# A change to a kernel

A Trainium2 kernel in raw Bass. Each change is traced through the code before it is run; then its result is given, and at the end why.

## The inputs

From the reference program:

~~~python
D_MODEL = 1024
BATCH = 1
SEQ = 512
DEPTH = 2
N_MIXERS = 2
HEAD_DIM = 64
A_Q_HEADS = 12
A_KV_HEADS = 4
A_GROUP = A_Q_HEADS // A_KV_HEADS
WINDOW = 128
BLOCK = 128
SPAN = BLOCK + 2 * WINDOW
B_HEADS = 12
GRID_W = 64
NB_ROWS_MAX = 8
NB_COLS = 16
MEM_HEADS = 4
MEM_LEN = 256
N_BUCKETS = 32
MAX_DISTANCE = 128
D_FF = -(-8 * D_MODEL // (3 * 256)) * 256
RMS_EPS = 1e-6
A_IN = (A_Q_HEADS + 2 * A_KV_HEADS + MEM_HEADS) * HEAD_DIM
B_IN = (3 * B_HEADS + MEM_HEADS) * HEAD_DIM
MIX_WIDTH = (A_Q_HEADS + MEM_HEADS) * HEAD_DIM
NEG = -1e30
DEPTH_2 = 1
CHUNK = 64
RWKV_HEAD_DIM = 64
RWKV_WIDTH = D_MODEL
RWKV_HEADS = RWKV_WIDTH // RWKV_HEAD_DIM
CONV_WIDTH = D_MODEL
CONV_KERNEL = 31
DECAY_LORA = D_MODEL // 16
A_LORA = D_MODEL // 16
V_LORA = D_MODEL // 32
G_LORA = D_MODEL // 8
D_FF_2 = -(-8 * D_MODEL // (3 * 256)) * 256
N_IN_COLS = 3 * RWKV_WIDTH + 2 * CONV_WIDTH + 2 * D_MODEL
LN_EPS = 1e-5
GN_EPS = 64e-5
_drawn_inputs = setup_inputs
def setup_inputs(seed=0):
    out = dict(first_inputs(seed))
    for name, value in second_inputs(seed + 1).items():
        if name != "x":
            out[name + "_2"] = value
    return out
def setup_inputs(seed=0):
    import zlib
    import numpy as np
    out = dict(_drawn_inputs(seed))
    spreads = {}
    factors = {'sink_a': 8.0,
     'post_ffn_norm_2': 3.04,
     'decay_w1_2': 3.373,
     'decay_w2_2': 3.676,
     'gn_w_2': 4.063,
     'gn_b_2': 48.262,
     'conv_b_2': 8.0,
     'conv_ln_b_2': 36.916,
     'conv_ln_w_2': 5.798}
    for name, (base, spread) in spreads.items():
        noise = np.random.default_rng([zlib.crc32(name.encode()), seed]).standard_normal(out[name].shape)
        drawn = base * np.exp(spread * noise) if base else spread * noise
        out[name] = __import__('jax').numpy.asarray(drawn.astype(out[name].dtype))
    for name, factor in factors.items():
        out[name] = (out[name] * factor).astype(out[name].dtype)
    return out
~~~

## The kernel

This version passes the check below. Parts that the changes do not touch are left out, as marked.

~~~python
import numpy as np
import concourse.bass as bass
from concourse import mybir
from contextlib import ExitStack
P = 128
D = 1024
KD = D // P
TOK = 512
NT = TOK // P
HD = 64
HEADS = 12
MEM = 256
# ... lines 13 to 16 left out
C = 64
NC = TOK // C
TAPS = 31
EPS_RMS, EPS_LN, EPS_GN = 1e-6, 1e-5, 64e-5
# ... lines 21 to 33 left out
V_DW = 32
N_VEC = 64
# ... lines 36 to 49 stand in the diff
    n = -rel
    half, exact = 16, 8
    far = np.maximum(np.abs(n), 1).astype(np.float32)
# ... lines 53 to 86 left out
M_STRICT, M_INCL, M_UP, M_LOW, M_EYE = 0, 1, 2, 3, 9
class Panel:
    def __init__(self, src, kc, scale=None, split=False):
        self.src, self.kc, self.scale, self.split = src, kc, scale, split
class Linear:
    def __init__(self, name, version, per_group):
        self.name, self.version, self.per_group = name, version, per_group
        self.panels = []
def build(nc, t, out, scratch):
# ... lines 96 to 99 left out
    with ctx:
# ... lines 101 to 104 left out
        sg = Signals()
        base = 16512
        cursor = [base]
        def at(name, shape, offset, dt=f32):
            return nc.alloc_sbuf_tensor_at(name, shape, dt, offset=offset)
        def take(name, shape, dt=f32):
            n = 4 * int(np.prod(shape[1:]))
            o = cursor[0]
# ... lines 113 to 126 stand in the diff
        row_sum = take("row_sum", [P, 2, 8])
        decay_end = take("decay_end", [P, KD, NC])
# ... lines 129 to 134 left out
        lora_g = at("lora_g", [P, TOK], o + 6144)
        cursor[0] = o + 8192
        x_off = cursor[0]
        x_res = take("x_res", [P, KD, TOK])
# ... lines 139 to 141 left out
        h_off = cursor[0]
        h_hi = take("h_hi", [P, KD, TOK], f32r)
        h_lo = take("h_lo", [P, KD, TOK], f32r)
        h_sq = at("h_sq", [P, KD, TOK], h_off + 16384)
        h_out = at("h_out", [P, KD, TOK], h_off)
# ... lines 147 to 152 left out
        hid = at("hid", [P, 2, TOK], ffo + 4096)
# ... lines 154 to 167 left out
        pre_sq = at("pre_sq", [P, KD, TOK], big + 2 * unit)
# ... lines 169 to 177 left out
        mem_sq = at("mem_sq", [P, KD, MEM], big + 2 * unit + 8192)
        mem_t = at("mem_t", [P, KD, MEM], big + 3 * unit)
        u_r, u_k, u_v, u_w, u_kk, u_b = (at(f"u_{n}", [P, KD, TOK], big + i * unit)
                                         for i, n in enumerate(("r", "k", "v", "w", "kk", "b")))
# ... lines 182 to 192 left out
        wk["xx"] = at("wk_xx", [P, RH, C], big + 3 * unit + 8192)
        state = at("state", [P, KD, 2 * HD], big + 3 * unit + 12288)
# ... lines 195 to 201 stand in the diff
        lora_t = [u_b[:, 4 + i, :] for i in range(2)]
        end = max(ro, ffo + 8192, so + 12288 + 3072 + 2048)
        assert end <= nc.sbuf_usable_end, (end, nc.sbuf_usable_end)
        ps = ctx.enter_context(nc.psum_tensor("ps", [P, 8, 512], f32))
        def vec(name, c, i=0):
            v = (V0[name] + i) * KD + c
            return vecs[:, v:v + 1]
# ... lines 209 to 212 left out
        def linear(name, version, per_group=1):
# ... lines 214 to 270 left out
        L = {}
# ... lines 272 to 284 left out
        used, hi_done, lo_done = sg["panel_used"], sg["w_hi_ready"], sg["w_lo_ready"]
        loaded = [sg[f"raw_loaded{i}"] for i in range(4)]
        bank_free = [sg[f"bank_free{i}"] for i in range(4)]
# ... lines 288 to 341 left out
        loaded_at, count = [], [0] * 4
# ... lines 343 to 346 left out
        def freed(eng, g):
            eng.wait_ge(bank_free[g % 4], g // 4 + 1)
# ... lines 349 to 358 left out
        def side(block):
            return slice(64 * block, 64 * block + 64)
# ... lines 361 to 400 left out
        tmp_flat = [at(f"tmpf{i}", [P, TOK], h_off + 2112 * i)[:, :] for i in range(10)]
        out_s = at("out_s", [P, NT, D], big)
        conv_steps = [(c, s) for c0 in range(0, KD, 2) for s in range(TAPS) for c in (c0, c0 + 1)]
        T_GATE = KD * 5
# ... lines 405 to 414 left out
        def _(sp):
# ... lines 416 to 419 left out
            for p, pan in enumerate(panels):
# ... lines 421 to 434 left out
                dst = raw[:, p % 4, 0:pan.kc, :]
                if pan.split:
                    sp.dma_start(dst[:, :, 0:64], pan.src[0]).then_inc(loaded[p % 4], 16)
# ... lines 438 to 447 stand in the diff
            def split_lo(upto):
# ... lines 449 to 597 left out
        def _(act):
# ... lines 599 to 601 left out
            def link(ins):
                own[0] += 1
                ins.then_inc(sg["act_own"], 1)
                act.wait_ge(sg["act_own"], own[0])
# ... lines 606 to 626 left out
            def copy_out(name, dst, scale=1.0):
                for i, b in groups(name):
                    nc.scalar.activation(dst(i), ps[:, b, 0:dst(i).free_size()], ACT.Copy,
                                         scale=scale).then_inc(bank_free[b], 1)
            def squares(src, dst, ready, count, width=TOK):
                for c in range(KD):
# ... lines 633 to 642 stand in the diff
                    nc.scalar.activation(h_hi[:, c, 0:width], src[:, c, 0:width], ACT.Copy,
                                         scale=(gain(c) if gain else 1.0)).then_inc(hh, 1)
                n["t"] += KD
            n["t"] = 0
            def prenorm(version, x_count, gain):
                squares(x_res, pre_sq, sg["x_new"], x_count)
                std()
                act.wait_ge(used, last_reader[version - 1])
                high(version, h_sq, gain)
            def prenorm_late(version, x_count, gain, name):
                act.wait_ge(used, last_reader[version - 1])
                for c in range(KD):
                    act.wait_ge(sg["x_new"], x_count + c + 1)
# ... lines 656 to 671 stand in the diff
                    if i % 2 == 0:
# ... lines 673 to 723 left out
            def values(name, width=TOK):
                def turned(c):
# ... lines 726 to 731 left out
                    else:
                        dst = vtok[:, 0:NT, c0:c0 + P] if name == "v0" else mv[:, int(name[2]), :, c0:c0 + P]
                        last = nc.scalar.activation(dst, ps[:, bank, 0:width], ACT.Copy)
                    last.then_inc(sg["v_placed"], 1)
                for c, b in groups(name):
                    nc.scalar.activation(v_chunk[c % 2][:, 0:width], ps[:, b, 0:width], ACT.Copy).then_inc(bank_free[b], 1)
# ... lines 738 to 746 stand in the diff
            for dst, src in vec_loads:
                act.dma_start(dst, src).then_inc(sg["vec_loaded"], 16)
            act.dma_start(x_in[:, :, :], t["x"][0].rearrange("(n p) d -> p n d", p=P)).then_inc(sg["x_loaded"], 16)
            act.dma_start(hot_s[:, :], t["bucket_hot"]).then_inc(sg["bucket_loaded"], 16)
            act.dma_start(table_s[:, :], t["t5_table"]).then_inc(sg["bucket_loaded"], 16)
# ... lines 752 to 759 stand in the diff
            values("mv0", MEM)
            act.wait_ge(used, last_reader[0])
            for c in range(KD):
                nc.scalar.activation(h_hi[:, c, 0:MEM], mem_t[:, c, :], ACT.Copy,
                                     scale=vec("norm_mem", c, 1)).then_inc(hh, 1)
# ... lines 765 to 796 left out
            for i, b in groups("conv_in"):
                if i % 2 == 0:
# ... lines 799 to 801 left out
                    nc.scalar.activation(gate_t[c % 2], ps[:, b, :], ACT.Sigmoid).then_inc(bank_free[b], 1)
            for i, b in groups("z"):
                if i >= 2:
                    act.wait_ge(sg[f"z_out{i % 2}"], 16 * (i // 2))
                nc.scalar.activation(z_t[i % 2], ps[:, b, :], ACT.Sigmoid).then_inc(bank_free[b], 1)
            for i, b in groups("rkv"):
# ... lines 808 to 815 stand in the diff
                                     bias=vec("conv_ln_b_2", c)).then_inc(sg["t_ready"], 1)
            act.wait_ge(used, last_reader[8])
# ... lines 818 to 824 left out
            for c in range(KD + 1):
                if c < KD:
                    nc.scalar.activation(u_kk[:, c, :], u_k[:, c, :], ACT.Copy, scale=vec("k_k_2", c))
                    if c >= 2:
                        act.wait_ge(sg["kk_sums"], c - 1)
                    nc.scalar.activation(tmp_flat[1 + 2 * (c % 2)], u_k[:, c, :], ACT.Square, scale=vec("k_k_2", c)
                                         ).then_inc(sg["kk_sq"], 1)
# ... lines 832 to 839 stand in the diff
                nc.scalar.activation(u_b[:, c, :], ps[:, 6 + c % 2, :], ACT.Sigmoid,
                                     bias=vec("a_0_2", c)).then_inc(sg["a_ready"], 1)
                act.wait_ge(sg["pre_w"], c + 1)
                nc.scalar.activation(u_w[:, c, :], ps[:, 2 + c % 2, :], ACT.Sigmoid,
                                     bias=vec("decay_w0_2", c)).then_inc(sg["w_sig"], 1)
# ... lines 845 to 857 left out
            for m, (kind, i) in enumerate(products):
# ... lines 859 to 866 left out
                for dst, src in parts(kind, 1, i, bank):
                    ins = nc.scalar.activation(dst, src, ACT.Copy)
                ins.then_inc(bank_out[bank], 1)
            for c in range(KD + 3):
# ... lines 871 to 879 stand in the diff
            act.wait_ge(used, last_reader[10])
            high(11, u_kk)
            evac_squares("out2", u_r, u_k)
# ... lines 883 to 922 stand in the diff
                    a, hi, lo = src[:, c, 0:width], h_hi[:, c, 0:width].bitcast(f32), h_lo[:, c, 0:width]
                    if gain:
                        nc.vector.scalar_tensor_tensor(lo, a, gain(c), hi, ALU.mult, ALU.subtract).then_inc(hl, 1)
                    else:
                        nc.vector.tensor_tensor(lo, a, hi, ALU.subtract).then_inc(hl, 1)
            def low_of_chunk(version, src, gain, c):
                dve.wait_ge(hh, KD * version + c + 1)
                nc.vector.scalar_tensor_tensor(h_lo[:, c, :], src[:, c, :], gain(c), h_hi[:, c, :].bitcast(f32),
                                               ALU.mult, ALU.subtract).then_inc(hl, 1)
# ... lines 932 to 950 stand in the diff
                spread()
                for c in range(KD + 1):
                    if c < KD:
# ... lines 954 to 957 left out
                        nc.vector.tensor_tensor(o, a, b, ALU.mult).then_inc(sg["t_ready"], 1)
# ... lines 959 to 966 stand in the diff
                n["copies"] = n.get("copies", 0) + 1
                dve.wait_ge(sg["r_copied"], n["copies"])
                l = L["gu" + tag]
                def low_of(f):
                    dve.wait_ge(sg["hid_hi_ready"], n["hid"] + f + 1)
# ... lines 972 to 990 left out
            def attention(layer):
# ... lines 992 to 1026 left out
                        output(i // 8 - 2)
                output(6)
# ... lines 1029 to 1034 stand in the diff
                dve.wait_ge(sg["load_t"], c + 2)
                nc.vector.tensor_copy(memT[:, c, :], ps[:, 4 + (c + 1) % 4, 0:MEM]).then_inc(sg["mem_t_copied"], 1)
            for c in range(KD):
                dve.wait_ge(sg["load_t"], c + 10)
                nc.vector.tensor_copy(x_res[:, c, :], ps[:, 4 + (c + 9) % 4, :]).then_inc(sg["x_new"], 1)
# ... lines 1040 to 1043 left out
            v = V0["k_a_2"] * KD
            nc.vector.tensor_scalar(omu[:, 3, :], vecs[:, v:v + KD], -1.0, 1.0, ALU.mult, ALU.add
# ... lines 1046 to 1060 stand in the diff
                                        ).then_inc(sg["t_ready"], 1)
            low(0, mem_t, lambda c: vec("norm_mem", c, 0), MEM)
# ... lines 1063 to 1116 left out
            for i in range(3 * KD):
                which, c = i // KD, i % KD
                g = L["rkv"].g0 + i
                u = (u_r, u_k, u_v)[which]
                dve.wait_ge(sg["rkv_own_part"], i + 1)
                nc.vector.scalar_tensor_tensor(u[:, c, 1:TOK], ps[:, g % 4, 0:TOK - 1], vec("mu_rkv_2", c, which),
# ... lines 1123 to 1143 stand in the diff
                                        ).then_inc(sg["conv_scaled"], 1)
            low(9, u_w)
            for c in range(KD):
                g = L["conv_out"].g0 + c
                dve.wait_ge(used, L["conv_out"].p0 + c + 1)
# ... lines 1149 to 1151 left out
                nc.vector.tensor_tensor(z_t[c % 2], ps[:, g % 4, :], gate_t[c % 2], ALU.mult).then_inc(bank_free[g % 4], 1)
            nc.vector.memset(w2_wide[64:128, :], 0.0)
            nc.vector.memset(a2_wide[0:64, :], 0.0)
            for i in (0, 2):
                ins = nc.vector.memset(tmp[i][:, :, 0:1], 1.0)
# ... lines 1157 to 1166 stand in the diff
                    a, b = tmp_flat[6 + c % 2], tmp_flat[8 + c % 2]
                    link(nc.vector.tensor_scalar(a, u_b[:, c, :], vec("k_a_2", c), omu[:, 3, c:c + 1], ALU.mult, ALU.add))
# ... lines 1169 to 1198 left out
            for m, (kind, i) in enumerate(products):
                banks = (2 * (m % 4), 2 * (m % 4) + 1)
                for half in range(2):
# ... lines 1202 to 1230 left out
                    else:
                        for dst, src in parts(kind, 0, i, bank):
                            ins = nc.vector.tensor_copy(dst, src)
                    ins.then_inc(bank_out[bank], 1)
            product_out(dve, "ys", NC - 1)
            for c in range(KD + 4):
                if c < KD:
                    dve.wait_ge(sg["y_sums"], c + 1)
# ... lines 1239 to 1258 stand in the diff
                g = L["rwkv_out"].g0 + c
                dve.wait_ge(used, L["rwkv_out"].p0 + c + 1)
                nc.vector.tensor_tensor(u_kk[:, c, :], ps[:, g % 4, :], u_kk[:, c, :], ALU.mult
                                        ).then_inc(bank_free[g % 4], 1)
                freed(dve, g)
# ... lines 1264 to 1307 stand in the diff
                    if g >= 4:
                        freed(pe, g - 4)
                    for q in range(l.per_group):
                        p = l.p0 + i * l.per_group + q
                        pan = panels[p]
                        pe.wait_ge(hi_done, p + 1)
                        pe.wait_ge(lo_done, p + 1)
                        wh, wl = w_hi[p % 2], w_lo[p % 2]
                        for k in range(pan.kc):
                            if l.version is not None:
                                if i == 0:
                                    pe.wait_ge(hh, KD * l.version + k + 1)
                                    pe.wait_ge(hl, KD * l.version + k + 1)
                                ah, al = h_hi[:, k, 0:width], h_lo[:, k, 0:width]
                            else:
                                f = q * 11 + k
                                if i == 0:
                                    pe.wait_ge(sg["hid_hi_ready"], n["hid"] + f + 1)
                                    pe.wait_ge(sg["hid_lo_ready"], n["hid"] + f + 1)
                                ah, al = hid_hi[:, f, :], hid_lo[:, f, :]
                            first, end = q == 0 and k == 0, q == l.per_group - 1 and k == pan.kc - 1
# ... lines 1329 to 1335 stand in the diff
                for g in range(L[name].g0 + L[name].groups - 4, L[name].g0 + L[name].groups):
                    freed(pe, g)
            def attention(layer):
# ... lines 1339 to 1385 left out
                            to_channels(k // 8 - 1)
# ... lines 1387 to 1394 stand in the diff
            def values(name, width=TOK):
                l = L[name]
                def turn(c):
# ... lines 1398 to 1401 left out
                    for w, (w0, m) in enumerate(V_WINDOWS[name]):
                        last = nc.tensor.transpose(ps[0:m, bank + w // 4, (w % 4) * P:(w % 4 + 1) * P],
                                                   v_chunk[c % 2][:, w0:w0 + m], ident[:, :])
# ... lines 1405 to 1411 stand in the diff
            last.then_inc(sg["load_t"], 1)
# ... lines 1413 to 1432 left out
            pe.wait_ge(sg["x_new"], KD)
# ... lines 1434 to 1442 stand in the diff
            prenorm()
            project("q0")
# ... lines 1445 to 1461 left out
            project("lora")
# ... lines 1463 to 1484 stand in the diff
                        pe.wait_ge(sg["a_ready"], c - 1)
# ... lines 1486 to 1502 left out
            for m, (kind, i) in enumerate(products):
                banks = (2 * (m % 4), 2 * (m % 4) + 1)
                for half in range(2):
# ... lines 1506 to 1557 left out
                    else:
# ... lines 1559 to 1580 left out
                        else:
# ... lines 1582 to 1584 left out
                            for h in range(RH):
                                c, e = h // 2, h % 2
                                dst = ps[side(e), bank, c * C:(c + 1) * C]
# ... lines 1588 to 1593 left out
            for m in range(len(products) - 4, len(products)):
# ... lines 1595 to 1633 stand in the diff
         "decay_w1_2", "decay_w2_2", "a_0_2", "a_1_2", "a_2_2", "g_1_2", "g_2_2", "k_k_2", "k_a_2", "r_k_2",
         "gn_w_2", "gn_b_2", "w_rwkv_out_2", "conv_dw_2", "conv_b_2", "conv_ln_w_2", "conv_ln_b_2",
# ... lines 1636 to 1661 left out
~~~

## The check

Each version is built for the chip and then run in the instruction-level simulator with its race detector on. The run must end, and the outputs must be finite and agree with the reference within bounds. A version can fail by a data race, a semaphore race, a deadlock, NaN or inf, wrong values, a read of memory that it has not written, or a refusal by the build. The simulator fills memory that was never written with NaN and refuses most reads of bytes that still belong to an earlier tile. The race detector takes semaphore waits and drains, with what follows from them, as order. Queue order serves between TensorE's matmuls and transposes, except in the row-tile case below; on another engine it does not order a compute instruction's write after an earlier compute instruction's read, whatever the distance. It also counts as data races, when nothing orders them, two engines on one PSUM bank and 32-partition quadrant, reads included; two matmuls from different row tiles of one tiling mode into one bank and quadrant; and two Pool instructions in which different Q7 cores both read or both write the same 16 partitions, the cores being counted from each operand's start partition. A wait on an engine's compute instruction covers its earlier compute instructions. Most reads of SBUF or PSUM bytes last written under another tensor's name are refused, padding included.

## Change 1, to the kernel above

~~~diff
--- before.py
+++ after.py
@@ -36,14 +36,6 @@
 def constants():
     c = {}
     c["ident"] = np.eye(P, dtype=np.float32)
-    e = np.zeros((P, NT, NT), np.float32)
-    for j in range(NT):
-        e[:, j, j] = 1.0
-    c["quarter_sum"] = e
-    s = np.zeros((NT, NT, P), np.float32)
-    for j in range(NT):
-        s[j, j, :] = 1.0
-    c["quarter_spread"] = s
     half = np.arange(P) // HD
     c["head_ones"] = (half[:, None] == half[None, :]).astype(np.float32)
     rel = np.arange(-255, 257)
@@ -113,14 +105,15 @@
             cursor[0] = o + (n + 31) // 32 * 32
             return at(name, shape, o, dt)
         ident = take("ident", [P, P])
-        quarter_sum = take("quarter_sum", [P, NT, NT])
-        quarter_spread = take("quarter_spread", [NT, NT, P])
         head_ones = take("head_ones", [P, P])
         masks = take("masks", [P, 10, C])
         vecs = take("vecs", [P, N_VEC * KD])
         omu = take("omu", [P, 4, KD])
         sinks = take("sinks", [P, HEADS])
-        q4 = take("q4", [NT, 3, P])
+        ones_col = take("ones_col", [P, 8])
+        eps = take("eps", [P, 8])
+        tok_stat = take("tok_stat", [P, 2, 8])
+        head_stat = take("head_stat", [P, 2, 2, 8])
         spread_off = cursor[0]
         spread_s = take("spread_s", [P, TOK])
         row_max = take("row_max", [P, 4])
@@ -195,7 +188,6 @@
         tmp = [at(f"tmp{i}", [P, NC, C + 1], h_off + 2112 * i) for i in range(10)]
         starts = at("starts", [P, TOK], h_off + 2112 * 10)
         w2_wide = at("w2_wide", [P, D], h_off + 2112 * 10 + 2048)
-        norms = at("norms", [P, 2, TOK], h_off + 2112 * 10 + 2048 + 4096)
         g2 = at("g2", [P, D], o_mem)
         gate_t = [u_b[:, i, :] for i in range(2)]
         z_t = [u_b[:, 2 + i, :] for i in range(2)]
@@ -438,10 +430,12 @@
                     sp.dma_start(dst[:, :, 64:128], pan.src[1]).then_inc(loaded[p % 4], 16)
                 else:
                     sp.dma_start(dst, pan.src).then_inc(loaded[p % 4], 16)
-            for i in range(NT):
-                sp.wait_ge(sg["out_ready"], 2 * i + 2)
-                sp.dma_start(out[0, i * P:(i + 1) * P, :], out_s[:, i, :]).then_inc(sg["stored"], 16)
-            sp.wait_ge(sg["stored"], 16 * NT)
+            for half in range(2):
+                for i in range(NT):
+                    sp.wait_ge(sg[f"out_ready{half}"], i + 1)
+                    sp.dma_start(out[0, i * P:(i + 1) * P, half * 512:half * 512 + 512],
+                                 out_s[:, i, half * 512:half * 512 + 512]).then_inc(sg["stored"], 16)
+            sp.wait_ge(sg["stored"], 16 * 2 * NT)
         @block.gpsimd
         def _(pool):
             nxt = [0]
@@ -633,10 +627,16 @@
                     act.wait_ge(ready, count + c + 1)
                     nc.scalar.activation(dst[:, c, 0:width], src[:, c, 0:width], ACT.Square).then_inc(sg["sq_ready"], 1)
                 n["sq"] += KD
-            def std(q=P):
+            def std(which=0, blocks=NT):
                 n["std"] += 1
-                act.wait_ge(sg["var_ready"], n["std"])
-                nc.scalar.activation(q4[:, 1, 0:q], q4[:, 0, 0:q], ACT.Sqrt).then_inc(sg["std_ready"], 1)
+                act.wait_ge(sg["sums_done"], n["std"])
+                nc.scalar.activation(tok_stat[:, 0, 0:blocks], ps[:, 4, 0:blocks], ACT.Sqrt, scale=1.0 / D,
+                                     bias=eps[:, which:which + 1]).then_inc(sg["std_ready"], 1)
+            def mean():
+                n["std"] += 1
+                act.wait_ge(sg["sums_done"], n["std"])
+                nc.scalar.activation(tok_stat[:, 1, 0:NT], ps[:, 4, 0:NT], ACT.Copy, scale=1.0 / D
+                                     ).then_inc(sg["row_ready"], 1)
             def high(version, src, gain=None, width=TOK):
                 for c in range(KD):
                     act.wait_ge(sg["t_ready"], n["t"] + c + 1)
@@ -656,16 +656,16 @@
                     nc.scalar.activation(h_hi[:, c, :], x_res[:, c, :], ACT.Copy, scale=gain(c)).then_inc(hh, 1)
                     nc.scalar.activation(pre_sq[:, c, :], x_res[:, c, :], ACT.Square).then_inc(sg["sq_ready"], 1)
                 n["sq"] += KD
+                std()
                 split_hi(L[name].p0 + 4)
-                std()
             def evac_squares(name, dst, sq, permuted=False):
                 for i, b in groups(name):
                     src, d, q = ps[:, b, :], dst[:, i, :], sq[:, i, :]
                     if permuted:
                         src = src.rearrange("p (c r) -> p r c", r=GRID_R)
                         d, q = (v.rearrange("p (r c) -> p r c", c=GRID_C) for v in (d, q))
-                    nc.scalar.activation(d, src, ACT.Copy).then_inc(sg["out_copied"], 1)
-                    nc.scalar.activation(q, src, ACT.Square).then_inc(bank_free[b], 1)
+                    nc.scalar.activation(q, src, ACT.Square).then_inc(sg["post_sq"], 1)
+                    nc.scalar.activation(d, src, ACT.Copy).then_inc(bank_free[b], 1)
             def ffn(tag):
                 for i, b in groups("gu" + tag):
                     f = i // 2
@@ -738,9 +738,7 @@
                     if c:
                         turned(c - 1)
                 turned(c)
-            for name, dst in (("ident", ident[:, :]), ("quarter_sum", quarter_sum[:, :, :]),
-                              ("quarter_spread", quarter_spread[:, :, :]), ("head_ones", head_ones[:, :]),
-                              ("chunk_masks", masks[:, :, :])):
+            for name, dst in (("ident", ident[:, :]), ("head_ones", head_ones[:, :]), ("chunk_masks", masks[:, :, :])):
                 act.dma_start(dst, t[name]).then_inc(sg["const_loaded"], 16)
             act.dma_start(mem_in[:, :, :], t["mem"][0].rearrange("(n p) d -> p n d", p=P)).then_inc(sg["mem_loaded"], 16)
             act.wait_ge(sg["rows_clear"], 1)
@@ -752,8 +750,9 @@
             act.dma_start(oow_s[:, :], t["out_of_window"]).then_inc(sg["bucket_loaded"], 16)
             act.dma_start(sinks[:, :], bass.AP(t["sink_a"].tensor, t["sink_a"].offset, [[0, P], [1, HEADS]])
                           ).then_inc(sg["sink_loaded"], 16)
+            act.wait_ge(sg["small_consts"], 1)
             squares(memT, mem_sq, sg["mem_t_copied"], 0, MEM)
-            std(MEM // NT)
+            std(blocks=MEM // P)
             split_hi(2)
             high(0, mem_t, lambda c: vec("norm_mem", c, 0), MEM)
             copy_out("mk0", lambda i: mkT[:, 0, i, :])
@@ -808,8 +807,9 @@
                 which, c = i // KD, i % KD
                 nc.scalar.activation((u_r, u_k, u_v)[which][:, c, :], ps[:, b, :], ACT.Copy,
                                      scale=omu[:, which, c:c + 1]).then_inc(sg["rkv_own_part"], 1)
+            mean()
             squares(u_kk, u_w, sg["conv_centered"], 0)
-            std()
+            std(1)
             for c in range(KD):
                 act.wait_ge(sg["conv_scaled"], c + 1)
                 nc.scalar.activation(u_w[:, c, :], u_kk[:, c, :], ACT.Silu, scale=vec("conv_ln_w_2", c),
@@ -832,8 +832,8 @@
                 if c >= 1:
                     act.wait_ge(sg["kk_sums"], c)
                     if c >= 3:
-                        act.wait_ge(sg["kk_ready"], c - 2)
-                    nc.scalar.activation(norms[:, (c - 1) % 2, :], ps[:, 4 + (c - 1) % 2, :], ACT.Sqrt
+                        act.wait_ge(sg["kk_rec"], c - 2)
+                    nc.scalar.activation(head_stat[:, (c - 1) % 2, 0, :], ps[:, 4 + (c - 1) % 2, 0:8], ACT.Sqrt
                                          ).then_inc(sg["kk_norm"], 1)
             for c in range(KD):
                 act.wait_ge(sg["pre_a"], c + 1)
@@ -871,9 +871,12 @@
                 if c < KD:
                     act.wait_ge(sg["y_centered"], c + 1)
                     nc.scalar.activation(u_k[:, c, :], u_r[:, c, :], ACT.Square).then_inc(sg["y_sq"], 1)
-                if c >= 3:
-                    act.wait_ge(sg["y_var"], c - 2)
-                    nc.scalar.activation(u_k[:, c - 3, :], u_k[:, c - 3, :], ACT.Sqrt).then_inc(sg["y_std"], 1)
+                if c >= 2 and c < KD + 2:
+                    act.wait_ge(sg["y_sq_sums"], c - 1)
+                    if c >= 4:
+                        act.wait_ge(sg["y_rec"], c - 3)
+                    nc.scalar.activation(head_stat[:, c % 2, 0, :], ps[:, (6, 2)[c % 2], 0:8], ACT.Sqrt,
+                                         scale=1.0 / HD, bias=eps[:, 2:3]).then_inc(sg["y_std"], 1)
             high(10, u_r)
             for i, b in groups("rwkv_out"):
                 pass
@@ -883,40 +886,33 @@
             std()
             prenorm_late(12, 40, lambda c: vec("pre_ffn_norm_2", c), "gu2")
             ffn("2")
+            for i in range(NT):
+                act.wait_ge(sg["out_t"], i + 1)
+                nc.scalar.activation(out_s[:, i, 0:512], ps[:, i, :], ACT.Copy).then_inc(sg["out_ready0"], 1)
         @block.vector
         def _(dve):
-            n = {"sum": 0, "rms": 0, "spread": 0, "hid": 0, "step": 0, "sq": 0, "gate": 0}
+            n = {"rms": 0, "spread": 0, "hid": 0, "step": 0, "post": 0, "gate": 0}
             own = [0]
             def link(ins):
                 own[0] += 1
                 ins.then_inc(sg["dve_own"], 1)
                 dve.wait_ge(sg["dve_own"], own[0])
-            def rstd(eps=EPS_RMS, q=P):
-                n["sum"] += 1
+            def rstd(blocks=NT):
                 n["rms"] += 1
-                dve.wait_ge(sg["sums_done"], n["sum"])
-                nc.vector.tensor_scalar(q4[:, 0, 0:q], ps[0:NT, 4, 0:q], 1.0 / D, eps, ALU.mult,
-                                        ALU.add).then_inc(sg["var_ready"], 1)
                 dve.wait_ge(sg["std_ready"], n["rms"])
-                nc.vector.reciprocal(q4[:, 2, 0:q], q4[:, 1, 0:q]).then_inc(sg["row_ready"], 1)
+                nc.vector.reciprocal(tok_stat[:, 1, 0:blocks], tok_stat[:, 0, 0:blocks]).then_inc(sg["row_ready"], 1)
             def spread():
                 n["spread"] += 1
                 dve.wait_ge(sg["spread_done"], n["spread"])
-            def sum_step(sq, c, ready):
-                ready(c)
-                if c == 0:
-                    return
-                dve.wait_ge(sg["sum_step"], n["step"])
-                ins = nc.vector.tensor_tensor(sq[:, 0, :], sq[:, 0, :], sq[:, c, :], ALU.add)
-                ins.then_inc(sg["sum_step"], 1)
-                n["step"] += 1
-            def sum_chunks(sq, ready):
-                for c in range(KD):
-                    sum_step(sq, c, ready)
-            def from_squares():
-                n["sq"] += KD
-                base = n["sq"] - KD
-                return lambda c: dve.wait_ge(sg["sq_ready"], base + c + 1)
+            def sum_squares(sq):
+                for c in range(KD - 1):
+                    n["post"] += 1
+                    dve.wait_ge(sg["post_sq"], n["post"])
+                    if c:
+                        dve.wait_ge(sg["sum_step"], n["step"])
+                        nc.vector.tensor_tensor(sq[:, 0, :], sq[:, 0, :], sq[:, c, :], ALU.add).then_inc(sg["sum_step"], 1)
+                        n["step"] += 1
+                n["post"] += 1
             def low(version, src, gain=None, width=TOK):
                 for c in range(KD):
                     dve.wait_ge(hh, KD * version + c + 1)
@@ -932,19 +928,16 @@
             def residual(post, late=None):
                 if post:
                     name, src, sq, gain = post
-                    sum_chunks(sq, lambda c: freed(dve, L[name].g0 + c))
+                    sum_squares(sq)
                     rstd()
                     spread()
-                steps = None if late == "last" else from_squares()
                 for c in range(KD + 3):
                     if post and c < KD:
+                        freed(dve, L[name].g0 + c)
                         nc.vector.scalar_tensor_tensor(src[:, c, :], src[:, c, :], gain(c), ps[:, 5, :],
                                                        ALU.mult, ALU.mult).then_inc(sg["post_scaled"], 1)
-                    if c >= 3 and late is None:
-                        sum_step(pre_sq, c - 3, steps)
-                    elif c >= 3 and late != "last":
+                    if c >= 3 and late:
                         low_of_chunk(late[0], x_res, late[1], c - 3)
-                return steps
             def prenorm(post, version, gain, permuted=False):
                 residual(post)
                 rstd()
@@ -959,8 +952,7 @@
                     if c >= 1:
                         low_of_chunk(version, h_sq, gain, c - 1)
             def ffn(post, version, gain, tag):
-                steps = residual(post, (version, gain))
-                sum_chunks(pre_sq, steps)
+                residual(post, (version, gain))
                 rstd()
                 spread()
                 nc.vector.tensor_copy(spread_s[:, :], ps[:, 5, :]).then_inc(sg["r_copied"], 1)
@@ -1029,6 +1021,10 @@
                 normalise(7)
                 output(7)
             nc.vector.memset(vec_rows[:, :, :], 0.0).then_inc(sg["rows_clear"], 1)
+            nc.vector.memset(ones_col[:, :], 1.0)
+            for i, e in enumerate((EPS_RMS, EPS_LN, EPS_GN)):
+                ins = nc.vector.memset(eps[:, i:i + 1], e)
+            ins.then_inc(sg["small_consts"], 1)
             dve.wait_ge(sg["load_t"], 1)
             nc.vector.tensor_copy(vecs[:, :], ps[:, 4, :]).then_inc(sg["vecs_ready"], 1)
             for c in range(KD):
@@ -1046,15 +1042,7 @@
                                     ).then_inc(sg["omu_ready"], 1)
             dve.wait_ge(sg["tvec_done"], 1)
             nc.vector.tensor_tensor(tvec_s[:, :], ps[0:HEADS, 7, :], oow_s[:, :], ALU.add).then_inc(sg["tvec_ready"], 1)
-            steps = from_squares()
-            for c in range(KD):
-                steps(c)
-                if c:
-                    dve.wait_ge(sg["sum_step"], n["step"])
-                    nc.vector.tensor_tensor(mem_sq[:, 0, :], mem_sq[:, 0, :], mem_sq[:, c, :], ALU.add
-                                            ).then_inc(sg["sum_step"], 1)
-                    n["step"] += 1
-            rstd(q=MEM // NT)
+            rstd(MEM // P)
             spread()
             for c in range(KD):
                 nc.vector.tensor_tensor(mem_t[:, c, :], memT[:, c, :], ps[:, 5, 0:MEM], ALU.mult
@@ -1123,21 +1111,11 @@
                                                u[:, c, 1:TOK], ALU.mult, ALU.add).then_inc(bank_free[g % 4], 1)
                 conv(4)
             conv(len(conv_steps))
-            for c in range(1, KD):
-                dve.wait_ge(sg["conv_step"], len(conv_steps))
-                dve.wait_ge(sg["sum_step"], n["step"])
-                nc.vector.tensor_tensor(u_w[:, 0, :], u_kk[:, 0, :] if c == 1 else u_w[:, 0, :], u_kk[:, c, :], ALU.add
-                                        ).then_inc(sg["sum_step"], 1)
-                n["step"] += 1
-            n["sum"] += 1
-            dve.wait_ge(sg["sums_done"], n["sum"])
-            nc.vector.tensor_scalar(q4[:, 2, :], ps[0:NT, 4, 0:P], 1.0 / D, None, ALU.mult).then_inc(sg["row_ready"], 1)
             spread()
             for c in range(KD):
                 nc.vector.tensor_tensor(u_kk[:, c, :], u_kk[:, c, :], ps[:, 5, :], ALU.subtract
                                         ).then_inc(sg["conv_centered"], 1)
-            sum_chunks(u_w, from_squares())
-            rstd(EPS_LN)
+            rstd()
             spread()
             for c in range(KD):
                 nc.vector.tensor_tensor(u_kk[:, c, :], u_kk[:, c, :], ps[:, 5, :], ALU.mult
@@ -1157,10 +1135,18 @@
             ins.then_inc(sg["temps_free"], 1)
             for c in range(KD):
                 dve.wait_ge(sg["kk_norm"], c + 1)
-                norm = norms[:, c % 2, :]
+                norm, inv = head_stat[:, c % 2, 0, :], head_stat[:, c % 2, 1, :]
                 link(nc.vector.tensor_scalar(norm, norm, 1e-12, None, ALU.max))
-                link(nc.vector.reciprocal(norm, norm))
-                nc.vector.tensor_tensor(u_kk[:, c, :], u_kk[:, c, :], norm, ALU.mult).then_inc(sg["kk_ready"], 1)
+                if c >= 2:
+                    dve.wait_ge(sg["kk_spread"], c - 1)
+                nc.vector.reciprocal(inv, norm).then_inc(sg["kk_rec"], 1)
+                if c >= 1:
+                    dve.wait_ge(sg["kk_spread"], c)
+                    nc.vector.tensor_tensor(u_kk[:, c - 1, :], u_kk[:, c - 1, :], ps[:, (c - 1) % 2, :], ALU.mult
+                                            ).then_inc(sg["kk_ready"], 1)
+            dve.wait_ge(sg["kk_spread"], KD)
+            nc.vector.tensor_tensor(u_kk[:, KD - 1, :], u_kk[:, KD - 1, :], ps[:, (KD - 1) % 2, :], ALU.mult
+                                    ).then_inc(sg["kk_ready"], 1)
             for c in range(KD + 1):
                 if c < KD:
                     dve.wait_ge(sg["a_ready"], c + 1)
@@ -1239,20 +1225,23 @@
                     nc.vector.scalar_tensor_tensor(u_r[:, c, :], ps[:, 4 + c % 2, :], -1.0 / HD, u_r[:, c, :], ALU.mult,
                                                    ALU.add).then_inc(sg["y_centered"], 1)
                 if 2 <= c < KD + 2:
-                    dve.wait_ge(sg["y_sq_sums"], c - 1)
-                    nc.vector.tensor_scalar(u_k[:, c - 2, :], ps[:, 6 + c % 2, :], 1.0 / HD, EPS_GN, ALU.mult, ALU.add
-                                            ).then_inc(sg["y_var"], 1)
+                    k = c - 2
+                    dve.wait_ge(sg["y_std"], k + 1)
+                    if k >= 2:
+                        dve.wait_ge(sg["y_spread"], k - 1)
+                    nc.vector.reciprocal(head_stat[:, k % 2, 1, :], head_stat[:, k % 2, 0, :]).then_inc(sg["y_rec"], 1)
                 if c >= 4:
                     k = c - 4
-                    y, inv = u_r[:, k, :], u_k[:, k, :]
-                    dve.wait_ge(sg["y_std"], k + 1)
-                    link(nc.vector.reciprocal(inv, inv))
-                    link(nc.vector.scalar_tensor_tensor(y, y, vec("gn_w_2", k), inv, ALU.mult, ALU.mult))
+                    y = u_r[:, k, :]
+                    dve.wait_ge(sg["y_spread"], k + 1)
+                    nc.vector.scalar_tensor_tensor(y, y, vec("gn_w_2", k), ps[:, (3, 7)[k % 2], :], ALU.mult, ALU.mult
+                                                   ).then_inc(sg["y_scaled"], 1)
+                    dve.wait_ge(sg["y_scaled"], k + 1)
                     if k == 0:
                         dve.wait_ge(sg["bonus_in"], 16 * KD)
                     link(nc.vector.scalar_tensor_tensor(y, u_v[:, k, :], vec("gn_b_2", k), y, ALU.add, ALU.add))
                     dve.wait_ge(sg["gate_done"], k + 1)
-                    nc.vector.tensor_tensor(y, y, ps[:, k % 4, :], ALU.mult).then_inc(sg["t_ready"], 1)
+                    nc.vector.tensor_tensor(y, y, ps[:, k % 2, :], ALU.mult).then_inc(sg["t_ready"], 1)
             low(10, u_r)
             dve.wait_ge(sg["merge_in"], 16 * 2 * KD)
             for c in range(KD):
@@ -1264,44 +1253,52 @@
                 nc.vector.tensor_tensor(u_kk[:, c, :], u_kk[:, c, :], u_b[:, c, :], ALU.add).then_inc(sg["t_ready"], 1)
             low(11, u_kk)
             ffn(("out2", u_r, u_k, lambda c: vec("post_mix_norm_2", c)), 12, lambda c: vec("pre_ffn_norm_2", c), "2")
-            residual(("down2", h_out, h_sq, lambda c: vec("post_ffn_norm_2", c)), "last")
-            for i in range(2 * NT):
+            residual(("down2", h_out, h_sq, lambda c: vec("post_ffn_norm_2", c)))
+            for i in range(NT, 2 * NT):
                 dve.wait_ge(sg["out_t"], i + 1)
-                nc.vector.tensor_copy(out_s[:, i // 2, (i % 2) * 512:(i % 2) * 512 + 512], ps[:, i, :]
-                                      ).then_inc(sg["out_ready"], 1)
+                nc.vector.tensor_copy(out_s[:, i - NT, 512:1024], ps[:, i, :]).then_inc(sg["out_ready1"], 1)
         @block.tensor
         def _(pe):
-            n = {"sum": 0, "hid": 0, "post": 0, "t": 0, "copies": 0}
-            def token_sums(src, width=TOK):
-                q = width // NT
-                if n["sum"]:
-                    pe.wait_ge(sg["row_ready"], n["sum"])
-                n["sum"] += 1
-                pe.wait_ge(sg["sum_step"], (KD - 1) * n["sum"])
-                for j in range(NT):
-                    last = nc.tensor.matmul(ps[0:NT, 4, 0:q], quarter_sum[:, j, :], src[:, 0, j * q:(j + 1) * q],
-                                            start=(j == 0), stop=(j == NT - 1))
-                last.then_inc(sg["sums_done"], 1)
+            n = {"sum": 0, "hid": 0, "post": 0, "t": 0, "copies": 0, "sq": 0, "step": 0, "out": 0}
+            def chunk_sums(src, first, last, blocks=NT):
+                for j in range(blocks):
+                    ins = nc.tensor.matmul(ps[:, 4, j:j + 1], src[:, j * P:(j + 1) * P], ones_col[:, 0:1],
+                                           start=(first and j == 0), stop=(last and j == blocks - 1))
+                if last:
+                    n["sum"] += 1
+                    ins.then_inc(sg["sums_done"], 1)
+            def squared(c):
+                pe.wait_ge(sg["sq_ready"], n["sq"] + c + 1)
+            def token_sums(src, ready, blocks=NT):
+                for c in range(KD):
+                    ready(c)
+                    chunk_sums(src[:, c, :], c == 0, c == KD - 1, blocks)
+                if ready == squared:
+                    n["sq"] += KD
             reader = []
-            def token_spread(read_by, count, width=TOK):
-                q = width // NT
+            def token_spread(read_by, count, blocks=NT):
                 pe.wait_ge(sg["row_ready"], n["sum"])
                 if reader:
                     pe.wait_ge(*reader.pop())
                 reader.append((sg[read_by], count))
-                for j in range(NT):
-                    last = nc.tensor.matmul(ps[:, 5, j * q:(j + 1) * q], quarter_spread[:, j, :], q4[:, 2, 0:q],
-                                            start=True, stop=True)
+                for j in range(blocks):
+                    last = nc.tensor.matmul(ps[:, 5, j * P:(j + 1) * P], tok_stat[:, 1, j:j + 1].broadcast_to([P, P]),
+                                            ident[:, :], start=True, stop=True)
                 last.then_inc(sg["spread_done"], 1)
             def residual(sq):
-                token_sums(sq)
+                n["step"] += KD - 2
+                pe.wait_ge(sg["sum_step"], n["step"])
+                chunk_sums(sq[:, 0, :], True, False)
+                n["out"] += KD
+                pe.wait_ge(sg["post_sq"], n["out"])
+                chunk_sums(sq[:, KD - 1, :], False, True)
                 n["post"] += KD
                 token_spread("post_scaled", n["post"])
             def prenorm():
-                token_sums(pre_sq)
+                token_sums(pre_sq, squared)
                 n["t"] += KD
                 token_spread("t_ready", n["t"])
-            def project(name, width=TOK, between=None):
+            def project(name, width=TOK, between=None, sums=None):
                 l = L[name]
                 for i in range(l.groups):
                     g = l.g0 + i
@@ -1329,7 +1326,15 @@
                             nc.tensor.matmul(ps[:, g % 4, 0:width], wh[:, k, :], ah, start=first, stop=False)
                             nc.tensor.matmul(ps[:, g % 4, 0:width], wl[:, k, :], ah, start=False, stop=False)
                             last = nc.tensor.matmul(ps[:, g % 4, 0:width], wh[:, k, :], al, start=False, stop=end)
-                        last.then_inc(used, 1)
+                            if sums is not None and i == 0:
+                                if end:
+                                    last.then_inc(used, 1)
+                                squared(k)
+                                chunk_sums(sums[:, k, :], k == 0, k == KD - 1)
+                        if sums is not None and i == 0:
+                            n["sq"] += KD
+                        else:
+                            last.then_inc(used, 1)
                     if between and i in between:
                         between[i]()
             def all_freed(name):
@@ -1387,8 +1392,7 @@
                 to_channels(7)
             def ffn(tag):
                 n["copies"] += 1
-                project("gu" + tag, between={2: lambda: token_sums(pre_sq),
-                                             3: lambda: token_spread("r_copied", n["copies"])})
+                project("gu" + tag, between={1: lambda: token_spread("r_copied", n["copies"])}, sums=pre_sq)
                 project("down" + tag)
                 n["hid"] += KF
                 residual(h_sq)
@@ -1405,7 +1409,8 @@
                     last.then_inc(sg["v_turned"], 1)
                 project(name, width, between={i: (lambda c=i - 1: turn(c)) for i in range(1, l.groups)})
                 turn(l.groups - 1)
-            pe.wait_ge(sg["const_loaded"], 16 * 5)
+            pe.wait_ge(sg["const_loaded"], 16 * 3)
+            pe.wait_ge(sg["small_consts"], 1)
             pe.wait_ge(sg["vec_loaded"], 16 * len(vec_loads))
             for i in range(4):
                 last = nc.tensor.transpose(ps[:, 4, i * P:(i + 1) * P], vec_rows[:, i, :], ident[:, :])
@@ -1434,9 +1439,9 @@
             pe.wait_ge(sg["bucket_loaded"], 16 * 3)
             nc.tensor.matmul(ps[0:HEADS, 7, :], table_s[:, :], hot_s[:, :], start=True, stop=True
                              ).then_inc(sg["tvec_done"], 1)
-            token_sums(mem_sq, MEM)
+            token_sums(mem_sq, squared, MEM // P)
             n["t"] += KD
-            token_spread("t_ready", n["t"], MEM)
+            token_spread("t_ready", n["t"], MEM // P)
             for i in range(2):
                 project(f"mk{i}", MEM)
                 values(f"mv{i}", MEM)
@@ -1463,22 +1468,38 @@
             project("conv_in")
             project("z")
             project("rkv")
-            token_sums(u_w)
+            token_sums(u_kk, lambda c: pe.wait_ge(sg["conv_step"], conv_steps.index((c, TAPS - 1)) + 1))
             token_spread("conv_centered", KD)
-            token_sums(u_w)
+            token_sums(u_w, squared)
             token_spread("conv_scaled", KD)
             project("conv_out")
             pe.wait_ge(sg["w2a2_loaded"], 16 * 3)
             pe.wait_ge(sg["lora_ready"], 2)
             pe.wait_ge(*reader[0])
             pe.wait_ge(sg["temps_free"], 1)
-            for c in range(KD):
-                pe.wait_ge(sg["kk_sq"], c + 1)
-                if c >= 2:
-                    pe.wait_ge(sg["kk_norm"], c - 1)
-                nc.tensor.matmul(ps[:, 4 + c % 2, :], head_ones[:, :], tmp_flat[1 + 2 * (c % 2)],
-                                 start=True, stop=True).then_inc(sg["kk_sums"], 1)
             all_freed("conv_out")
+            for c in range(KD + 1):
+                if c < KD:
+                    pe.wait_ge(sg["kk_sq"], c + 1)
+                    if c >= 2:
+                        pe.wait_ge(sg["kk_norm"], c - 1)
+                    for j in range(NT):
+                        last = nc.tensor.matmul(ps[:, 4 + c % 2, 2 * j:2 * j + 2],
+                                                tmp_flat[1 + 2 * (c % 2)][:, j * P:(j + 1) * P], head_ones[:, 0:P:HD],
+                                                start=True, stop=True)
+                    last.then_inc(sg["kk_sums"], 1)
+                if c >= 1:
+                    k = c - 1
+                    pe.wait_ge(sg["kk_rec"], k + 1)
+                    if k >= 2:
+                        pe.wait_ge(sg["kk_ready"], k - 1)
+                    for j in range(NT):
+                        for e in range(2):
+                            last = nc.tensor.matmul(
+                                ps[side(e), k % 2, j * P:(j + 1) * P],
+                                head_stat[:, k % 2, 1, 2 * j + e:2 * j + e + 1].broadcast_to([P, HD]),
+                                ident[:, :], start=True, stop=True)
+                    last.then_inc(sg["kk_spread"], 1)
             for c in range(KD + 1):
                 if c < KD:
                     if c >= 2:
@@ -1595,39 +1616,54 @@
                 product_out(pe, *products[m])
             pe.wait_ge(sg["g2_loaded"], 16)
             def gate(c):
-                nc.tensor.matmul(ps[:, c % 4, :], g2[:, c * P:(c + 1) * P], lora_g[:, :], start=True, stop=True
+                nc.tensor.matmul(ps[:, c % 2, :], g2[:, c * P:(c + 1) * P], lora_g[:, :], start=True, stop=True
                                  ).then_inc(sg["gate_done"], 1)
-            for c in range(KD + 2):
-                if 2 <= c < 6:
+            for c in range(KD + 3):
+                if 2 <= c < 4:
                     gate(c - 2)
                 if c < KD:
                     if c >= 2:
                         pe.wait_ge(sg["y_centered"], c - 1)
                     nc.tensor.matmul(ps[:, 4 + c % 2, :], head_ones[:, :], u_r[:, c, :], start=True, stop=True
                                      ).then_inc(sg["y_sums"], 1)
-                if c >= 2:
+                if 2 <= c < KD + 2:
                     k = c - 2
                     pe.wait_ge(sg["y_sq"], k + 1)
                     if k >= 2:
-                        pe.wait_ge(sg["y_var"], k - 1)
-                    nc.tensor.matmul(ps[:, 6 + k % 2, :], head_ones[:, :], u_k[:, k, :], start=True, stop=True
-                                     ).then_inc(sg["y_sq_sums"], 1)
-            for c in range(4, KD):
-                pe.wait_ge(sg["t_ready"], T_GATE + c - 3)
+                        pe.wait_ge(sg["y_std"], k - 1)
+                    for j in range(NT):
+                        last = nc.tensor.matmul(ps[:, (6, 2)[k % 2], 2 * j:2 * j + 2], u_k[:, k, j * P:(j + 1) * P], head_ones[:, 0:P:HD],
+                                                start=True, stop=True)
+                    last.then_inc(sg["y_sq_sums"], 1)
+                if c >= 3:
+                    k = c - 3
+                    pe.wait_ge(sg["y_rec"], k + 1)
+                    if k >= 2:
+                        pe.wait_ge(sg["y_scaled"], k - 1)
+                    for j in range(NT):
+                        for e in range(2):
+                            last = nc.tensor.matmul(
+                                ps[side(e), (3, 7)[k % 2], j * P:(j + 1) * P],
+                                head_stat[:, k % 2, 1, 2 * j + e:2 * j + e + 1].broadcast_to([P, HD]),
+                                ident[:, :], start=True, stop=True)
+                    last.then_inc(sg["y_spread"], 1)
+            for c in range(2, KD):
+                pe.wait_ge(sg["t_ready"], T_GATE + c - 1)
                 gate(c)
             pe.wait_ge(sg["t_ready"], T_GATE + KD)
             project("rwkv_out")
             project("out2")
             residual(u_k)
             ffn("2")
-            pe.wait_ge(sg["x_new"], 7 * KD)
             all_freed("down2")
-            for i in range(2 * NT):
-                for q in range(4):
-                    c = 4 * (i % 2) + q
-                    last = nc.tensor.transpose(ps[:, i, q * P:(q + 1) * P], x_res[:, c, (i // 2) * P:(i // 2 + 1) * P],
-                                               ident[:, :])
-                last.then_inc(sg["out_t"], 1)
+            pe.wait_ge(sg["post_scaled"], 6 * KD)
+            for half in range(2):
+                pe.wait_ge(sg["x_new"], 6 * KD + 4 * half + 4)
+                for i in range(NT):
+                    for q in range(4):
+                        last = nc.tensor.transpose(ps[:, NT * half + i, q * P:(q + 1) * P],
+                                                   x_res[:, 4 * half + q, i * P:(i + 1) * P], ident[:, :])
+                    last.then_inc(sg["out_t"], 1)
 NAMES = ["x", "mem", "w_in_a", "sink_a", "w_in_b", "t5_table", "w_mem_kv", "w_out", "w_gu", "w_down",
          "norm_mix_pre", "norm_mix_post", "norm_mem", "norm_ffn_pre", "norm_ffn_post", "pre_mix_norm_2",
          "post_mix_norm_2", "pre_ffn_norm_2", "post_ffn_norm_2", "w_in_2", "mu_rkv_2", "mu_wag_2", "decay_w0_2",
~~~

### Trace

1. Hunks, in diff order.
- Constants: quarter_sum and quarter_spread go. `ones_col`, `eps`, `tok_stat`, `head_stat` arrive; q4 and norms go.
- SP: the store is split into halves on `out_ready0`/`out_ready1`.
- ACT: `std`/`mean` read bank 4 into `tok_stat`. `prenorm_late` runs `std()` before `split_hi`. `evac_squares` squares first (`post_sq`), then copies (`bank_free`).
- ACT: three constant DMAs, a `small_consts` wait, kk and y square roots into `head_stat`, half of the output copies.
- DVE: `rstd`, `sum_squares`, `residual`, conv mean, kk loop, y loop, output copies.
- PE: `chunk_sums`, `token_spread`, sums inside `project`, kk spreads in banks 0/1, y banks (6,2), (3,7), gates in banks 0/1, final transposes.

2. New constants: who writes them before use? DVE memsets `ones_col` and the three eps columns, and the last memset increments `small_consts`. ACT and PE both wait on it before the first `std` and first `chunk_sums`. Constant loads are three DMAs, and PE waits `16 * 3`. Closed.

3. Does `chunk_sums` accumulate correctly? Chunk 0, j=0 has start=True, which clears the bits of bank 4. Chunk 0, j=1..3 finds them clear and overwrites; chunks 1..7 add. The Trainium skill's PSUM page gives exactly this idiom for disjoint columns. During `project` the other groups lie in banks 0-3, so their starts leave bank 4 alone.

4. Bank 4 reuse: the `row_ready` wait at the head of the sums is gone. Each sum is followed by a `token_spread` that waits `row_ready` at `n["sum"]`, after ACT's read. The next sum comes later on PE, so the reader is covered. `mean()` increments `row_ready` itself, after a `sums_done` that follows all earlier increments. `std_ready` counts only `std` calls and matches `n["rms"]`.

5. `sum_squares`: c=0 waits only; c=1..6 make 6 adds. PE adds `KD - 2` = 6 to its step count, then sums sq[:,0], waits `post_sq` for 8 and sums sq[:,7]. DVE raises `n["post"]` by 7 plus 1. The scaling waits `freed`, which now follows the Copy into src. Counts agree.

6. Conv mean: PE waits `conv_steps.index((c, TAPS - 1)) + 1`, which is 61 for c=0, 62 for c=1 and 248 for c=7. DVE then subtracts after `spread_done`, which follows 248, so its removed `conv_step` wait is replaced. ACT writes u_w only after `conv_centered`.

7. `prenorm_late`: can `std()` before `split_hi(L[name].p0 + 4)` starve PE? The sums sit in group 0, which needs panel p0 split. Whether the preceding `groups` calls split it ahead is in left-out lines, so this stays undecided. `used` is incremented at the end of group 0, before the k=7 sum. ACT and DVE reach the next work only through `sums_done` or `std_ready`, which covers that read, provided `gu` has one panel per group (left out).

8. kk loop. Sums for chunk c go to bank 4 + c%2, eight columns 2j+e, all read by ACT. Slot 0 of head_stat for chunk c-1 waits `kk_rec` at c-2, which is chunk c-3 done. Slot 1 waits `kk_spread` at c-1. PE c=3 wants `kk_rec` 3 and `kk_ready` 1; DVE gives ready 1 at its c=1. At the last trip PE spread 7 wants `kk_rec` 8 and `kk_ready` 6, and DVE c=7 gives rec 8 after ready 6. No cycle. The broadcast operand times ident gives stat[n] on 64 rows per side, as wanted.

9. y loop, data side. Chunk k's variance goes to bank 6 or 2, the spread to 3 or 7, gates to 0 or 1. Slot reuse in head_stat: ACT at c waits `y_rec` c-3, which is chunk c-4; DVE waits `y_spread` k-1. Banks are disjoint and reads are covered.

10. y loop, progress. Who issues the gates? Inside the PE loop, `if 2 <= c < 4: gate(c - 2)` issues gates 0 and 1 only. Gates 2..7 come in `for c in range(2, KD)`, after all of `for c in range(KD + 3)`. DVE ends each trip with `dve.wait_ge(sg["gate_done"], k + 1)`, k = c-4. Trip c=4 wants 1 and c=5 wants 2: both met. Trip c=6 (k=2) wants 3. Can PE leave its loop before that?

11. DVE at c=6, in order: centres chunk 6 (`y_centered` 7), reciprocal of chunk 4 (`y_rec` 5), waits `y_spread` 3, scales (`y_scaled` 3), adds, then waits `gate_done` 3. PE meanwhile:
- c=6: spread 3 needs `y_rec` 4 and `y_scaled` 2: met.
- c=7: spread 4 needs `y_rec` 5 and `y_scaled` 3: met.
- c=8: square sums 6 need `y_sq` 7 and `y_std` 5: both obtainable, as `y_centered` is 7. Then spread 5 has `pe.wait_ge(sg["y_rec"], k + 1)` with k=5, so 6.

`y_rec` 6 is the reciprocal of chunk 5, which DVE issues at c=7, behind its `gate_done` 3 wait. `gate_done` stands at 2, and gate(2) sits behind PE's c=8.

12. Can anything else raise either semaphore? `gate_done` rises only in `gate`, and `y_rec` only at that reciprocal, both in the printed y code. ACT cannot help: its square roots feed `y_std` only. In the earlier code four gates were issued inside the loop and PE's last trip wanted only `y_var` 6, which DVE issued at c=7, before its first wait beyond four gates at c=8. The new spread's dependence on DVE removes that escape. The cycle is closed on every schedule.

13. Final part: `x_new` 52 then 56 and `post_scaled` 48 agree with six residuals. Transposes fill banks 0-3 then 4-7, ACT and DVE copy disjoint columns, SP waits per half. It is reached only after the y loop.

14. Ranking: step 11 is a certain mutual wait between PE (`y_rec` 6) and DVE (`gate_done` 3). Step 7 is only undecided and would also be a stall. Nothing printed before the y loop shows a race, bad value or refusal. The forecast is a hang.

Verdict before the run: it deadlocks (chance of passing: 3 in 100).

### Result

The version deadlocked.

~~~text
DeadlockException: Deadlock detected!
simulate(): machine quiescent with 8 timeline(s) still parked — deadlock:
  Core 0: DVE waits for PE, PE waits for DVE.
  Core 0: DVE is stuck at I-8470 (TensorTensor, kernel.py:1244): gate_done (Sem223) is 2 and must be >= 3. PE I-21103 (Matmult, kernel.py:1619) would add 1, but comes 32 instructions after I-21067, where PE is stuck; 5 more instructions would add to it.
  Core 0: PE is stuck at I-21067 (EventSemaphore, just before kernel.py:1645): y_rec (Sem204) is 5 and must be >= 6. DVE I-8475 (Reciprocal, kernel.py:1232) would add 1, but comes 3 instructions after I-8470, where DVE is stuck; 2 more instructions would add to it.
  Core 0: SP is stuck at I-756 (DMACopy, kernel.py:432): w_lo_ready (Sem102) is 246 and must be >= 247. PL I-2092 (TensorTensor, kernel.py:458) would add 1, but comes 1 instruction after I-2091, where PL is stuck; 73 more instructions would add to it.
  Core 0: PL is stuck at I-2091 (EventSemaphore, just before kernel.py:458): w_hi_ready (Sem101) is 246 and must be >= 247. ACT I-5104 (Activation, kernel.py:610) would add 1, but comes 16 instructions after I-5075, where ACT is stuck; 73 more instructions would add to it.
  Core 0: ACT is stuck at I-5075 (Activation, kernel.py:873): y_centered (Sem200) is 7 and must be >= 8. DVE I-8472 (TensorScalarPtr, kernel.py:1225) would add 1, but comes 1 instruction after I-8470, where DVE is stuck.
~~~

## Trying a fix

Step 11 found this: PE, stuck at y_rec 5 of 6, has gate(2) behind its loop, while DVE, at gate_done 2 of 3, holds reciprocal 6. Gates 2 to 7 must move inside the loop; ACT, PL and SP are only stuck behind this pair.

~~~diff
--- before.py
+++ after.py
@@ -1622,4 +1622,7 @@
                 if 2 <= c < 4:
                     gate(c - 2)
+                elif c >= 5:
+                    pe.wait_ge(sg["t_ready"], T_GATE + c - 4)
+                    gate(c - 3)
                 if c < KD:
                     if c >= 2:
@@ -1648,7 +1651,4 @@
                                 ident[:, :], start=True, stop=True)
                     last.then_inc(sg["y_spread"], 1)
-            for c in range(2, KD):
-                pe.wait_ge(sg["t_ready"], T_GATE + c - 1)
-                gate(c)
             pe.wait_ge(sg["t_ready"], T_GATE + KD)
             project("rwkv_out")
~~~

Trips 5 to 10 issue gates 2 to 7. At trip c, the `t_ready` wait needs DVE trip c-1, whose y sums and square sums come from PE trip c-1, and whose spread and gate come from trip c-2, so no cycle remains. Each gate still waits for the reader of its bank two chunks earlier. The new wait adds coupling, but its counts match. The main risk is a fault in the later tail that the deadlock hid. Chance of passing: 84 in 100.

The patched version passed the check.

The run confirms the order of gates, spreads and products; it was not run on a chip. The patch cures the fault and keeps the change.

The forecast's "spread and gate come from trip c-2" is false for the gate at c=5 and c=6: gate 0 comes from trip 2 and gate 1 from trip 3, each one trip earlier. "Gates 2 to 7 must move inside the loop" is too strict: gates 2 to 4 would do, since PE's last trip wants `y_rec` 8 and `y_scaled` 6, and DVE issues both at its c=9 before it waits for `gate_done` 6. "Each gate still waits" holds for gates 2 to 7.

From c=5, PE's sums also come behind a wait for a product.

## Why change 1 failed

The deciding rule comes from the code: each engine's program order plus semaphore counts. Before the change, four gates in the loop and no spread on PE let the loop finish before DVE needed a fifth gate.

A chip would be harmed too, since the Trainium skill's page on debugging hangs lists an unsatisfiable set of semaphore waits as a cause of hangs.

The trace in hindsight. The forecast of a hang was right, and steps 10 and 11 decided it.

Step 12 is false in "PE's last trip wanted only `y_var` 6": that trip (k=7) also waited for `y_sq` 8. ACT gives that after `y_centered` 8, which DVE issued at its c=7, so the old loop still ended.

Step 7 rested on left-out lines. The failing run reached the y loop, so the earlier `gu` projections did not stall. The pass of the patched version, which leaves those lines alone, settles the order for "gu2" and the race doubt as far as the check goes. Step 13's part was not reached in the failing version; the patched version ran it and passed.

To carry over. When a change adds a wait on another engine inside a loop, and work issued only after that loop feeds that engine, compare the first trip where each engine needs the other's next increment, with the number of items issued inside the loop.
